# Two-layer conditioned transformer block with neighbourhood attention, convolution, and feed-forward layers

A Trainium2 kernel in Tile, and a series of changes to it. Each change is traced through the code, then its result is given.

The kernel keeps most activations channel-major in [128, 512] tiles drawn from a pool of 76 SBUF slots, and accumulates matmuls in eight PSUM banks. Most fp32 matmul operands are split into a high and a low part, and `mm3` issues three matmuls per such product. The attention loop is a software pipeline over 32 head-and-block steps: a turn codes scores, exponentials, scaling, transposes and output matmuls for different steps. The generators `keys` and `conv_norm` and the queues `lv` and `lg` are stepped inside the same turns, so the generator yields decide in which turn an instruction is coded. The framework tracks every tile access and inserts the waits between engines; a slot or bank returns after the last coded access of its tile.

## The inputs

The reference program's inputs, by name, type and shape:

~~~text
x: float32 [1, 512, 1024]
c: float32 [1, 1024]
ctx: float32 [1, 256, 1024]
c_ctx: float32 [1024]
ada_w: float32 [1, 1024, 6144]
ada_b: float32 [1, 6144]
norm1_g: float32 [1, 1024]
w_in: float32 [1, 1024, 2560]
na_rpb: float32 [1, 8, 15, 31]
sg_norm_g: float32 [1, 256]
sg_norm_b: float32 [1, 256]
sg_w: float32 [1, 4, 128, 128]
sg_b: float32 [1, 4, 128]
cv_w: float32 [1, 31, 256]
cv_b: float32 [1, 256]
cv_norm_g: float32 [1, 256]
cv_norm_b: float32 [1, 256]
w_out: float32 [1, 1024, 1024]
norm2_g: float32 [1, 1024]
ffn_w_up: float32 [1, 1024, 5632]
ffn_conv_w: float32 [1, 3, 2816]
ffn_conv_b: float32 [1, 2816]
ffn_w_down: float32 [1, 2816, 1024]
final_norm_g: float32 [1024]
norm_mix_pre_2: float32 [1, 1024]
w_in_2: float32 [1, 1024, 5120]
conv_mix_w_2: float32 [1, 3, 512]
w_att_branch_2: float32 [1, 512, 1024]
w_conv_branch_2: float32 [1, 512, 1024]
w_out_2: float32 [1, 1024, 1024]
norm_mix_post_2: float32 [1, 1024]
norm_ffn_pre_2: float32 [1, 1024]
w_up_2: float32 [1, 1024, 5632]
conv_ffn_w_2: float32 [1, 3, 5632]
w_down_2: float32 [1, 2816, 1024]
norm_ffn_post_2: float32 [1, 1024]
~~~

## The kernel

This version passes the check below. Parts that the changes do not touch are left out, as marked.

~~~python
import itertools
from contextlib import ExitStack
import numpy as np
import concourse.bass as bass
import concourse.tile as tile
from concourse import mybir
from concourse._compat import with_exitstack
F32 = mybir.dt.float32
F32R = mybir.dt.float32r
AF = mybir.ActivationFunctionType
ALU = mybir.AluOpType
AX = mybir.AxisListType
P = 128
T = 512
D = 1024
KD = D // P
CTX = 256
NEG = -1e30
EPS = 1e-6
FF = 2816
KF = FF // P
ATT_W = 512
KEY0 = (0, 64, 192, 256)
PAT = (0, 1, 1, 2)
def _chan(v):
    v = np.asarray(v)
    return np.ascontiguousarray(v.reshape(-1, P).T)
_PARAMS = {}
def _param_table():
    at, out = 0, {}
    for name, n in (
        ("ada_b", 48), ("norm1_g", 8), ("norm2_g", 8), ("final_norm_g", 8),
        ("cv_b", 2), ("cv_norm_g", 2), ("cv_norm_b", 2), ("cv_w", 62), ("ffn_conv_w", 66),
        ("ffn_conv_b", 22), ("norm_mix_pre_2", 8), ("norm_mix_post_2", 8), ("norm_ffn_pre_2", 8),
        ("norm_ffn_post_2", 8), ("conv_mix_w_2", 12), ("conv_ffn_w_2", 132),
# ... lines 36 to 39 left out
PCOL, NPCOL = _param_table()
def _bias_index():
    qc, qr = np.arange(16)[:, None], np.arange(8)[None, :]
    kc, kr = np.arange(32)[:, None], np.arange(8)[None, :]
    out = np.empty((P, 3, 256), np.int64)
    for pat, (b, a) in enumerate(((0, 0), (1, 8), (3, 32))):
        qcol = (16 * b + qc + 0 * qr).reshape(-1)
        qrow = (0 * qc + qr).reshape(-1)
# ... lines 48 to 57 left out
    f32 = np.float32
    parts = []
    for name, (_, n) in PCOL.items():
        a = g[name]
        if name in ("cv_w", "ffn_conv_w", "conv_mix_w_2", "conv_ffn_w_2"):
            a = a[0]
            parts.append(a.reshape(a.shape[0], -1, P).transpose(2, 1, 0).reshape(P, n))
        else:
            parts.append(_chan(a.reshape(-1)))
    out = {"params": np.concatenate(parts, 1)}
    sgb = g["sg_b"][0]
    out["rows"] = np.concatenate(
        [
            np.broadcast_to(g["sg_norm_g"].reshape(1, 256), (P, 256)),
            np.broadcast_to(g["sg_norm_b"].reshape(1, 256), (P, 256)),
            np.repeat(sgb[0:2], 64, axis=0),
            np.repeat(sgb[2:4], 64, axis=0),
        ],
        1,
    )
    out["sg_wT"] = g["sg_w"][0].transpose(2, 0, 1).reshape(P, 512)
    rpb = np.concatenate([g["na_rpb"][0].reshape(8, -1), np.full((8, 1), NEG, f32)], 1)
    out["rpb"] = rpb[:, _bias_index()]
    out["ada_wT"] = g["ada_w"][0].T
    out["c_rows"] = np.concatenate([g["c"].reshape(1, D), g["c_ctx"].reshape(1, D)], 1).reshape(4, T)
    out["xT"] = g["x"][0].T
    out["xTc"] = g["x"][0].reshape(8, 64, D).transpose(2, 1, 0).reshape(D, T)
    out["ctxT"] = g["ctx"][0].T
    for name in ("w_in", "w_out", "ffn_w_up", "ffn_w_down", "w_in_2", "w_att_branch_2",
                 "w_conv_branch_2", "w_out_2", "w_up_2", "w_down_2"):
        out[name] = g[name][0]
    return {k: np.ascontiguousarray(v) for k, v in out.items()}
NSLOT = 76
YY = (1, 2, 1)
CNN = 18
NP = ()
SP = (7, 7, 7, 7)
AHEAD = 2
HALF = (slice(0, 256), slice(256, 512))
@with_exitstack
def program(ctx: ExitStack, tc: tile.TileContext, A, outT):
    nc = tc.nc
    V, S, G, PE = nc.vector, nc.scalar, nc.gpsimd, nc.tensor
    def pool(name, bufs, space=None, stack=ctx):
        kw = {"space": space} if space else {"reuse_waits": "tile"}
        return stack.enter_context(tc.tile_pool(name=name, bufs=bufs, **kw))
    ps = pool("ps", 8, bass.MemoryType.PSUM)
    cp = pool("const", 1)
    sm = pool("small", 2)
    wraw_p, whi_p, wlo_p = pool("wraw", 3), pool("whi", 4), pool("wlo", 4)
    sl = pool("slots", NSLOT)
    ctx.enter_context(tc.manual_schedule())
    def bank(name="bank", cols=T):
        return ps.tile([P, cols], F32, tag="b", name=name, padded_shape=[P, T])
    def slot(dt=F32, name="slot", cols=T):
        t = sl.tile([P, T], dt, tag="s", name=name)
        return t if cols == T else t[:, :cols]
    def pair(name, cols=T):
        return slot(F32R, name + "_hi", cols), slot(F32R, name + "_lo", cols)
    def mm3(out, lhs, rhs, start, stop, **kw):
        PE.matmul(out, lhs[0], rhs[0], start=start, stop=False, **kw)
        PE.matmul(out, lhs[0], rhs[1], start=False, stop=False, **kw)
        PE.matmul(out, lhs[1], rhs[0], start=False, stop=stop, **kw)
    def split(hi, lo, src, scale=None, eng=None):
        if scale is None:
            S.activation(hi, src, AF.Copy)
            (eng or V).tensor_sub(lo, src, hi)
        else:
            S.activation(hi, src, AF.Copy, scale=scale)
            V.scalar_tensor_tensor(lo, src, scale, hi, op0=ALU.mult, op1=ALU.subtract)
    class Stream:
        def __init__(self):
            self.pieces, self.units, self.raw, self.got, self.owed = [], [], [], [], []
            self.limit = 1 << 30
        def load(self, p):
            while len(self.raw) <= min(p, len(self.pieces) - 1):
                w, k0, nk, c0, ncol = self.pieces[len(self.raw)]
                raw = wraw_p.tile([P, 2048], F32, tag="wraw", name="wraw")[:, : nk * ncol]
                raw = raw.rearrange("p (k n) -> p k n", n=ncol)
                nc.sync.dma_start(raw, w[k0 * P : (k0 + nk) * P, c0 : c0 + ncol].rearrange("(k p) n -> p k n", p=P))
                self.raw.append(raw)
        def hi(self, u):
            while len(self.got) <= min(u, len(self.units) - 1):
# ... lines 141 to 144 left out
                hi = whi_p.tile([P, 1024], F32R, tag="whi", name="whi")
                lo = wlo_p.tile([P, 1024], F32R, tag="wlo", name="wlo")
# ... lines 147 to 150 left out
        def lo(self):
            while self.owed:
                l, src, h = self.owed.pop(0)
                V.tensor_sub(l, src, h)
        def early(self, u):
            return max(u, min(u + AHEAD, self.limit))
        def need(self, u):
            if len(self.got) <= min(self.early(u), len(self.units) - 1):
                self.hi(self.early(u))
            if self.owed:
                self.lo()
            return self.got[u]
    ws = Stream()
    class Proj:
        def __init__(self, w, c0, nk, ncol=256, wide=False):
            self.nk, self.at = nk, {}
            first = len(ws.pieces)
            segs = [(k0, min(8, nk - k0)) for k0 in range(0, nk, 8)]
            ws.pieces += [(w, k0, n, c0, ncol) for k0, n in segs]
            if wide:
# ... lines 171 to 176 left out
            for m in range(0, ncol // P, per):
                for s, (k0, n) in enumerate(segs):
                    for k in range(n):
                        for q in range(per):
                            self.at[m + q, k0 + k] = (len(ws.units), k, q * P)
                    ws.units.append((first + s, slice(0, n), slice(m * P, (m + per) * P)))
        def part(self, m, k, n=P):
            u, kk, c = self.at[m, k]
            return [t[:, kk, c : c + n] for t in ws.need(u)]
    def tile_gen(pj, m, acts, b, ts=slice(0, T), ks=None):
        for n, k in enumerate(ks or range(pj.nk)):
            mm3(b[:, ts], pj.part(m, k), [a[:, ts] for a in acts[k]], n == 0, n == pj.nk - 1)
            yield 3
    def tiles(pj, ms, acts, evac):
        for m in ms:
            b = bank()
            yield from tile_gen(pj, m, acts, b)
            ws.hi(ws.early(pj.at[m, pj.nk - 1][0] + 1))
            evac(m, b)
            ws.lo()
            tick()
    def run(gen):
        for _ in gen:
            pass
    def take(gen, n):
        for _ in range(n):
            if next(gen, None) is None:
                return
    class Later:
        def __init__(self):
            self.todo, self.rate, self.due = [], 0.0, 0.0
        def add(self, cost, fn, *a):
            self.todo.append((cost, fn, a))
        def tick(self, part=1.0):
            self.due += self.rate * part
            while self.todo and self.due >= self.todo[0][0]:
                cost, fn, a = self.todo.pop(0)
                self.due -= cost
                fn(*a)
            if not self.todo:
                self.due = 0.0
        def rest(self):
            self.until(0)
        def until(self, left):
            while len(self.todo) > left:
                _, fn, a = self.todo.pop(0)
                fn(*a)
    lv, lg = Later(), Later()
    ada_sums, ada_ends = [], []
    def tick(part=1.0):
        while ada_ends:
            ada_end(*ada_ends.pop(0))
        while ada_sums:
            ada_sum()
        lv.tick(part)
        lg.tick(part)
    def rsqrt_col(ssq, n, pre=None):
        def col(name):
            return sm.tile([P, 4], F32, tag=name, name=name)[:, :n]
# ... lines 236 to 243 left out
        r = col("rr")
        V.reciprocal(r, s)
        t = col("rt")
        V.tensor_mul(t, r, r)
# ... lines 248 to 252 left out
    def sqrt_table():
        S.activation(warm, ones, AF.Sqrt)
    def col_sums(parts, blocks):
        b = bank("sums", cols=len(blocks))
        for i, blk in enumerate(blocks):
            for j, a in enumerate(parts):
                PE.matmul(b[:, i : i + 1], a[:, blk * P : (blk + 1) * P], ones,
                          start=(j == 0), stop=(j == len(parts) - 1))
        return b
    def bcast(col, n):
        b = bank("bc", cols=n * P)
        for i in range(n):
            PE.matmul(b[:, i * P : (i + 1) * P], col[:, i : i + 1].to_broadcast([P, P]), ident,
                      start=True, stop=True)
        return b
# ... lines 268 to 276 left out
    def qk_proj(hp):
        return Proj(w2, hp * P, 8, P), Proj(w2, 512 + hp * P, 8, P)
    p_qk = [None] * 4
    p_cv = [None] * 2
    def cv_proj(j):
        return [Proj(w2, c + 256 * j, 8) for c in (2048, 2560, 1536)]
# ... lines 283 to 299 left out
    for k in range(KD):
# ... lines 301 to 303 left out
        if k == 0:
            crow = slot(name="crow")
            S.dma_start(crow[0:4, :], A["c_rows"])
            par = cp.tile([P, NPCOL], F32, name="par")
            S.dma_start(par, A["params"])
    def pc(name, i, n=1):
        a = PCOL[name][0]
        return par[:, a + i : a + i + n]
    ones = cp.tile([P, 1], F32, name="ones")
    G.memset(ones, 1.0)
    ident = cp.tile([P, P], F32, name="ident")
# ... lines 315 to 317 left out
    warm = cp.tile([P, 1], F32, name="warm")
    S.activation(warm, ones, AF.Silu)
    mod = cp.tile([P, 48], F32, name="mod")
    modc = cp.tile([P, 16], F32, name="modc")
    def silu_row(i):
        b = bank("c")
        PE.matmul(b, ident[0:4, i : i + 1].to_broadcast([4, P]), crow[0:4, :], start=True, stop=True)
        t = slot(name="srow")
        S.activation(t, b, AF.Silu)
        return t
    def ada_raw(j):
        out = [slot(name="ada") for _ in range(2)]
        for q in range(2):
            nc.sync.dma_start(out[q], A["ada_wT"][j * P : (j + 1) * P, q * T : (q + 1) * T])
        return out
    def ada_part(raw, j, q, vec, dst):
        init = dst[:, j : j + 1] if q else pc("ada_b", j)
        V.tensor_tensor_reduce(slot(name="adaj"), raw[q], srow[2 * vec + q], 1.0, init,
                               op0=ALU.mult, op1=ALU.add, accum_out=dst[:, j : j + 1])
# ... lines 337 to 352 left out
    gs = cp.tile([P, 8], F32, name="gs")
# ... lines 354 to 358 left out
    def first_w(p):
        wr = wraw_p.tile([P, 2048], F32, tag="wraw", name="wraw")[:, : 2 * NF * P].rearrange("p (k n) -> p k n", k=2)
        nc.sync.dma_start(wr, w_in[p * 256 : (p + 1) * 256, W0 : W0 + NF * P].rearrange("(k p) n -> p k n", p=P))
        for kk in range(2):
            fw[2 * p + kk] = wr[:, kk, :]
    def first_mod(k, parts=range(4)):
        for p in parts:
            j = KD + k if p < 2 else k
            ada_part(raws[j], j, p % 2, 0, mod)
        if 3 in parts:
            first_gs(k)
    def first_gs(k):
        V.scalar_tensor_tensor(gs[:, k : k + 1], mod[:, KD + k : KD + k + 1], 1.0, pc("norm1_g", k), op0=ALU.add, op1=ALU.mult)
    def first_split(k):
        wr = fw[k]
        hi = whi_p.tile([P, 1024], F32R, tag="whi", name="whi")[:, : NF * P]
        lo = wlo_p.tile([P, 1024], F32R, tag="wlo", name="wlo")[:, : NF * P]
        S.activation(hi, wr, AF.Copy)
        G.tensor_sub(lo, wr, hi)
        fw[k] = hi, lo
    def first_h(k):
        h[k] = pair("h")
        g_, s_ = gs[:, k : k + 1], mod[:, k : k + 1]
        S.activation(h[k][0], xs[k], AF.Identity, scale=g_, bias=s_)
        S.activation(xs[k], xs[k], AF.Identity, scale=g_, bias=s_)
    def first_mm(k):
        V.tensor_sub(h[k][1], xs[k], h[k][0])
        hi, lo = fw.pop(k)
        for m in range(NF):
            mm3(first[m], (hi[:, m * P : (m + 1) * P], lo[:, m * P : (m + 1) * P]), h[k], k == 0, k == KD - 1)
# ... lines 389 to 428 left out
    gmean = cp.tile([P, 2], F32, name="gmean")
# ... lines 430 to 432 left out
    center = cp.tile([P, P], F32, name="center")
# ... lines 434 to 437 left out
    def by_row(ap):
        return ap.rearrange("p (c r) -> p r c", r=8)
    def rows_of(ap):
        return ap.rearrange("p (r c) -> p r c", r=8)
    sig, vg, u = [None] * 2, [None] * 2, [None] * 2
    ag = [None] * 2
    JG = 11
# ... lines 445 to 447 left out
    modg = sm.tile([P, 2, 2 * KD - JG], F32, tag="modg", name="modg", bufs=1)
    def modc_mul(js):
        out = []
        for j in js:
            for q in range(2):
                t = slot(name="modt")
                G.tensor_mul(t, raws[j][q], srow[2 + q])
                out.append((j, q, t))
        return out
    def modc_sum(ts):
        for j, q, t in ts:
            S.activation(t, t, AF.Copy, accum_out=modg[:, q, j - JG : j - JG + 1])
    lv.rate = 3.2
    def first_out():
        for m in range(2):
            sig[m] = slot(name="sig")
            S.activation(rows_of(sig[m]), by_row(first[4 + m]), AF.Sigmoid)
            ag[m] = slot(name="ag")
            V.tensor_mul(rows_of(ag[m]), by_row(first[2 + m]), rows_of(sig[m]))
        for m in range(2):
            vg[m] = slot(name="vg")
            S.activation(rows_of(vg[m]), by_row(first[m]), AF.Gelu_apprx_tanh)
    def evac_u(m, b):
        u[m] = slot(name="u")
        S.activation(rows_of(u[m]), by_row(b), AF.Gelu_apprx_tanh)
    qp, kp, kcp = [None] * 4, [None] * 4, [None] * 4
    def evac_q(i, b):
        qp[i] = pair("q")
        split(*qp[i], b, scale=0.125)
    mg0 = modc_mul(range(JG, JG + 3))
    first_out()
# ... lines 479 to 492 left out
    rc_ = rsqrt_col(col_sums((cacc, csq), (0, 1)), 2)
    sgp = pair("sg")
    split(*sgp, sgw, eng=G)
    mg1 = modc_mul(range(JG + 3, 2 * KD))
    mv = sm.tile([P, 8], F32, tag="mv", name="mv", bufs=1)
# ... lines 498 to 510 left out
    for i in range(4):
        st = sm.tile([P, 6], F32, tag="st", name="st")
        V.bn_stats(st, vt_[i])
        V.bn_aggr(mv[:, 2 * i : 2 * i + 2], st)
    sd = sm.tile([P, 4], F32, tag="sd", name="sd")
    V.tensor_scalar_add(sd, mv.rearrange("p (i s) -> p s i", s=2)[:, 1, :], EPS)
    S.activation(sd, sd, AF.Sqrt)
    V.reciprocal(sd, sd)
    vn = []
    for i in range(4):
# ... lines 521 to 528 left out
    def make_hc():
# ... lines 530 to 532 left out
        V.tensor_add(modc[:, JG:], modg[:, 0, :], modg[:, 1, :])
        V.tensor_add(modc[:, JG:], modc[:, JG:], pc("ada_b", JG, 2 * KD - JG))
        gsc = cp.tile([P, 8], F32, name="gsc")
        V.scalar_tensor_tensor(gsc, modc[:, 8:16], 1.0, pc("norm1_g", 0, 8), op0=ALU.add, op1=ALU.mult)
        for k in range(KD):
            t = slot(F32R, "hc")
            hc.append((t[:, :CTX], t[:, CTX:]))
            g_, s_ = gsc[:, k : k + 1], modc[:, k : k + 1]
            S.activation(hc[k][0], cs[k], AF.Identity, scale=g_, bias=s_)
            G.tensor_scalar(cs[k], cs[k], g_, s_, op0=ALU.mult, op1=ALU.add)
            V.tensor_sub(hc[k][1], cs[k], hc[k][0])
# ... lines 544 to 557 left out
    NV = 21
    conv = []
    def tap(m, i):
        o = slice(max(0, 15 - i), min(T, T + 15 - i))
        return o, ag[m][:, o.start + i - 15 : o.stop + i - 15], pc("cv_w", m * 31 + i)
    def tap_v(m, i, acc, start):
        o, src, w = tap(m, i)
        if start:
            V.tensor_scalar(acc, src, w, pc("cv_b", m), op0=ALU.mult, op1=ALU.add)
        else:
            V.scalar_tensor_tensor(acc[:, o], src, w, acc[:, o], op0=ALU.mult, op1=ALU.add)
    def tap_g(m, i, acc):
        o, src, w = tap(m, i)
        t = slot(name="tapt")
        G.tensor_scalar(t[:, o], src, w, 0.0, op0=ALU.mult, op1=ALU.add)
        G.tensor_add(acc[:, o], acc[:, o], t[:, o])
    n_mods = len(lv.todo)
    for m in range(2):
        acc, accg = slot(name="cacc"), slot(name="cacg")
        order = [15] + [i for i in range(31) if i != 15]
        for n, i in enumerate(order[:NV]):
            lv.add(0.66, tap_v, m, i, acc, n == 0)
        lg.add(0.2, lambda a: G.memset(a, 0.0), accg)
# ... lines 581 to 584 left out
    def ada_get(j):
        ada_live[j] = ada_raw(j)
    def ada_vec(j, q):
        ada_part(ada_live[j], j, q, 0, mod)
        if q:
            del ada_live[j]
    def ada_pool(j, q):
        t = slot(name="modt")
        G.tensor_mul(t, ada_live[j][q], srow[q])
        if q:
            del ada_live[j]
        ada_sums.append((j, q, t))
    def ada_sum():
        j, q, t = ada_sums.pop(0)
        a = adag[j % 4]
        S.activation(t, t, AF.Copy, accum_out=a[:, q : q + 1])
        if q:
            ada_ends.append((j, a))
    def ada_end(j, a):
        V.scalar_tensor_tensor(mod[:, j : j + 1], a[:, 0:1], pc("ada_b", j), a[:, 1:2], op0=ALU.add, op1=ALU.add)
    adag = [cp.tile([P, 2], F32, name=f"adag{i}") for i in range(4)]
    def ada_queue(js, later, fn, cost):
        for j in js:
            for q in range(2):
                later.add(cost, fn, j, q)
    n_later = len(lv.todo) - n_mods
    lv.rate, lg.rate = 3.0, 2.6
    pa = ExitStack()
    bp = pool("bias", 2, stack=pa)
    biases = {}
    def load_bias(hd):
        t = bp.tile([P, 4, 256], F32, tag="bias", name="bias")
        nc.sync.dma_start(t[:, 0:3, :], A["rpb"][hd])
        G.memset(t[:, 3, :], 0.0)
        biases[hd] = t
    vt = [pair(f"v{i}") for i in range(4)]
    vc = [pair(f"vc{i}") for i in range(2)]
    vs = [pair(f"vs{i}") for i in range(3)]
    def v_tile(pj, half, src, i, dst):
        cols = slice(256 * half, 256 * half + 256)
        b = bank("v", cols=256)
        for k in range(KD):
            mm3(b, [src[k][q][:, i * P : (i + 1) * P] for q in range(2)], pj.part(0, k, 256), k == 0, k == KD - 1)
        split(dst[0][:, cols], dst[1][:, cols], b)
        tick(0.5)
    for i in range(4):
        if i == 1:
            make_hc()
        v_tile(p_v[0], 0, h, i, vt[i])
        split(*vn[i], vt_[i])
    for i in range(2):
        v_tile(p_v[0], 0, hc, i, vc[i])
    for i in range(4):
        v_tile(p_v[1], 1, h, i, vt[i])
        if i in (0, 2):
            gating(i // 2)
    for i in range(3):
        for q in range(2):
            G.tensor_scalar(vs[i][q][0:64, :], vt[i][q][64:128, :], 1.0, 0.0, op0=ALU.mult, op1=ALU.add)
            G.tensor_scalar(vs[i][q][64:128, :], vt[i + 1][q][0:64, :], 1.0, 0.0, op0=ALU.mult, op1=ALU.add)
    for i in range(2):
        v_tile(p_v[1], 1, hc, i, vc[i])
    del vn, sgp, vg, vt_, xs, mg0, mg1, xsq, srow[2:]
    cs.clear()
    load_bias(0)
    def keys():
        for i in range(4):
            b, bc_ = bank("k"), bank("kc", cols=CTX)
            for k in range(KD):
                w_ = p_k[i // 2].part(i % 2, k)
                mm3(b, w_, h[k], k == 0, k == KD - 1)
                mm3(bc_, w_, hc[k], k == 0, k == KD - 1)
                yield 6
            kp[i] = pair("k")
            split(*kp[i], b)
            t = slot(F32R, "kc")
            kcp[i] = (t[:, :CTX], t[:, CTX:])
            split(*kcp[i], bc_)
            tick(1.5)
        h.clear()
        hc.clear()
    cat = [pair(f"cat{i}") for i in range(4)] + [None] * 4
    NA, LAG, OUT = 32, 2, 5
    AG, AV, FETCH = 8, 4, 8
    st_e, st_t, st_p, st_o = {}, {}, {}, {}
    def att_scores(n):
        hd, blk = divmod(n, 4)
        hp, j = divmod(hd, 2)
        r = slice(64 * j, 64 * j + 64)
        qs = slice(blk * P, (blk + 1) * P)
        ks = slice(KEY0[blk], KEY0[blk] + 256)
        s = bank("s")
        q2 = [t[r, qs] for t in qp[hp]]
        mm3(s[:, :256], q2, [t[r, ks] for t in kp[hp]], True, True)
        mm3(s[:, 256:], q2, [t[r, :] for t in kcp[hp]], True, True)
        return s
    def att_exp(n, s):
        hd, blk = divmod(n, 4)
        e = slot(name="e")
        nm = sm.tile([P, 1], F32, tag="nm", name="nm", bufs=4)
        pat = PAT[blk]
        V.tensor_tensor_reduce(e.rearrange("p (a b) -> p a b", a=2), s.rearrange("p (a b) -> p a b", a=2),
                               biases[hd][:, pat :: 3 - pat, :], -1.0, 3e38, op0=ALU.add, op1=ALU.min, accum_out=nm)
        den = sm.tile([P, 1], F32, tag="den", name="den", bufs=4)
        S.activation(e, e, AF.Exp, bias=nm, scale=-1.0, accum_out=den)
        st_e[n] = [e, den]
    def att_norm(n):
        e, den = st_e[n]
        rd = sm.tile([P, 1], F32, tag="rd", name="rd", bufs=4)
        V.reciprocal(rd, den)
        if n % 4 in NP:
            G.tensor_scalar(e, e, rd, 0.0, op0=ALU.mult, op1=ALU.add)
        else:
            S.activation(e, e, AF.Copy, scale=rd)
    def att_turn(n):
        e, _ = st_e.pop(n)
        pt = bank("pt")
        for c in range(4):
            PE.transpose(pt[:, c * P : (c + 1) * P], e[:, c * P : (c + 1) * P], ident)
        st_t[n] = pt
    def att_hi(n):
        st_p[n] = pair("pt")
        S.activation(st_p[n][0], st_t[n], AF.Copy)
    def att_lo(n):
        V.tensor_sub(st_p[n][1], st_t.pop(n), st_p[n][0])
    def att_out(n):
        hd, blk = divmod(n, 4)
        vsl = slice(hd * 64, hd * 64 + 64)
        if blk == 0:
            st_o[hd] = bank("o")
        p_ = st_p.pop(n)
        for c, v_ in enumerate((vt[:2], vs[:2], vs[1:], vt[2:])[blk] + vc):
            mm3(st_o[hd][0:64, blk * P : (blk + 1) * P], [t[:, vsl] for t in v_],
                [t[:, c * P : (c + 1) * P] for t in p_], blk == 0 and c == 0, blk == 3 and c == 3, skip_group_check=True)
    def att_done(n):
        hd, blk = divmod(n, 4)
        if blk == 3:
            hp, j = divmod(hd, 2)
            r = slice(64 * j, 64 * j + 64)
            split(*[rows_of(t[r, :]) for t in cat[hp]], by_row(st_o.pop(hd)[0:64, :]))
    lv.rate, lg.rate = 0.5, 1.3
    rsv = sm.tile([P, 16], F32, tag="rsv", name="rsv", bufs=1)
    rsr = sm.tile([P, 16], F32, tag="rsr", name="rsr", bufs=1)
    rst = sm.tile([P, 16], F32, tag="rst", name="rst", bufs=1)
    cen = []
    def conv_norm():
        for i in range(2):
            cat[4 + i] = pair(f"cat{4 + i}")
            split(*cat[4 + i], sgo[i], eng=G)
        for m in range(2):
            acc, accg = conv[m]
            V.tensor_add(acc, acc, accg)
        for _ in range(YY[0]):
            yield 1
        for m in range(2):
            b = bank("center")
            PE.matmul(b, center, conv[m][0], start=True, stop=True)
            yield 1
            t = slot(name="cen")
            S.activation(t, b, AF.Copy)
            s2 = slot(name="sq")
            G.tensor_mul(s2, t, t)
            cen.append(t)
            for _ in range(YY[1]):
                yield 1
            vb = bank("var", cols=8)
            for i in range(4):
                PE.matmul(vb[:, 2 * i : 2 * i + 2], s2[:, i * P : (i + 1) * P], gmean, start=True, stop=True)
            V.tensor_scalar_add(rsv[:, 8 * m : 8 * m + 8], vb, EPS)
            yield 1
        S.activation(rsr, rsv, AF.Ln)
        S.activation(rsr, rsr, AF.Exp, scale=-0.5)
        yield 1
        V.tensor_mul(rst, rsr, rsr)
        V.tensor_mul(rst, rst, rsv)
        V.tensor_scalar(rst, rst, -0.5, 1.5, op0=ALU.mult, op1=ALU.add)
        V.tensor_mul(rsr, rsr, rst)
        for m in range(2):
            wide = slot(name="wide")
            V.tensor_copy(wide.rearrange("p (g c) -> p g c", c=64), rsr[:, 8 * m : 8 * m + 8].unsqueeze(2).to_broadcast([P, 8, 64]))
            yield 1
            for _ in range(YY[2]):
                yield 1
            b = bank("rsb")
            for i in range(4):
                PE.matmul(b[:, i * P : (i + 1) * P], wide[:, i * P : (i + 1) * P], ident, start=True, stop=True)
            yield 1
            V.tensor_mul(cen[m], cen[m], b)
        ts = [slot(name="silu") for _ in range(2)]
        for m in range(2):
            S.activation(cen[m], cen[m], AF.Identity, scale=pc("cv_norm_g", m), bias=pc("cv_norm_b", m))
        yield 1
        for m in range(2):
            G.tensor_scalar(ts[m], cen[m], -1.0, 87.0, op0=ALU.mult, op1=ALU.min)
        yield 1
        for m in range(2):
            S.activation(ts[m], ts[m], AF.Exp)
        yield 1
        for m in range(2):
            V.tensor_scalar_add(ts[m], ts[m], 1.0)
            V.reciprocal(ts[m], ts[m])
        yield 1
        for m in range(2):
            G.tensor_mul(cen[m], cen[m], ts[m])
        yield 1
        yield 1
        for m in range(2):
            cat[6 + m] = pair(f"cat{6 + m}")
            split(*cat[6 + m], cen[m])
    kg = keys()
    take(kg, KD + 1)
    cn = conv_norm()
    ada_g, ada_v = (range(16, 16 + AG), range(32, 40 - AV)), (range(40 - AV, 40), range(16 + AG, 32))
    fetch = [j for g, v in itertools.zip_longest(ada_g[0], ada_v[0]) for j in (g, v) if j is not None]
    fetch += [*ada_g[1], *ada_v[1]]
    ada_queue(ada_g[0], lg, ada_pool, 1.3)
    ada_queue(ada_v[0], lv, ada_vec, 0.62)
    CN = NA - CNN
    ko_out = (4, 5, 0, 1, 2, 6, 7, 3)
    begun = []
    S.activation(warm, ones, AF.Ln)
    for n in range(NA + 7):
        if n < NA:
            if n % 4 == 0 and n < NA - 4:
                load_bias(n // 4 + 1)
            while kp[n // 8] is None:
                take(kg, 1)
            s = att_scores(n)
        if 0 <= n - LAG < NA:
            att_turn(n - LAG)
        take(kg, 1)
        if 0 <= n - 1 < NA:
            att_norm(n - 1)
        if n < NA:
            att_exp(n, s)
        if 0 <= n - LAG < NA:
            att_hi(n - LAG)
        if 0 <= n - LAG - 1 < NA:
            att_lo(n - LAG - 1)
        if 0 <= n - OUT < NA:
            att_out(n - OUT)
        if 0 <= n - OUT - 1 < NA:
            att_done(n - OUT - 1)
        take(kg, 2 if n < 6 else 1)
        if n == NA - 22:
            lg.rate = 1.0
        if n == CN:
            lv.until(2 * AV)
            lg.until(2 * AG)
        if n >= CN:
            take(cn, 1)
        if n >= FETCH and fetch:
            ada_get(fetch.pop(0))
        if n >= NA:
            q = (n - NA) % 3
            if q == 0 and len(begun) < 2:
                b = bank()
                begun.append((tile_gen(p_out[0], len(begun), cat, b, ks=ko_out), b))
            if n < NA + 6:
                take(begun[-1][0], 2 if q < 2 else 1)
        tick()
    pa.close()
    def ended_by_norm(pjs, late, acts, evac, square, chain, follow=None, between=None, begun=(), after=None):
        nk = pjs[0].nk
        acc = slot(name="ssq")
        whole = 8 - late
        def early(m, b, i0):
            i = i0 + m
            evac(i, b, slice(0, T))
            t = acc if i == 0 else slot(name="sq")
            square(i, t, b, slice(0, T))
            if i:
                G.tensor_add(acc, acc, t)
        for i, (g, b) in enumerate(begun):
            run(g)
            early(i, b, 0)
            tick()
        for i in range(len(begun), whole):
            run(tiles(pjs[i // 2], (i % 2,), acts, lambda m, b: early(i % 2, b, i - i % 2)))
        if between:
            between()
        sqrt_table()
        ends = {i: (bank(), slot(name="sq")) for i in range(whole, 8)}
        def half(ts):
            for i in range(whole, 8):
                b, t = ends[i]
                yield from tile_gen(pjs[i // 2], i % 2, acts, b, ts)
                evac(i, b, ts)
                square(i, t, b, ts)
        def sums(hf):
            return rsqrt_col(col_sums([acc] + [ends[i][1] for i in range(whole, 8)], (2 * hf, 2 * hf + 1)), 2)
# ... lines 876 to 906 left out
    def ffn_up(pjs, late_args, acts, evac_a, evac_b, between=None, begun=(), after=None, start=None):
        bs = [bank() for _ in range(4)]
        def pair_gen(q, ts):
            gens = [tile_gen(pjs[0][q], m, acts, bs[2 * q + m], ts) for m in range(2)]
            for _ in zip(*gens):
                yield 6
        def follow(ts):
            return pair_gen(0, ts), pair_gen(1, ts)
        ws.limit = pjs[0][1].at[1, 0][0]
        ended_by_norm(*late_args, follow, between, begun, after)
        def rest():
            for j in range(1, KF // 2):
                for pj, ev in zip(pjs[j], (evac_a, evac_b)):
                    yield from tiles(pj, (0, 1), acts, lambda m, b: ev(2 * j + m, b))
        g = rest()
        if start:
            start(g)
        for n, b in enumerate(bs):
            (evac_b if n > 1 else evac_a)(n % 2, b)
            take(g, SP[n])
# ... lines 927 to 931 left out
    gs2 = cp.tile([P, 8], F32, name="gs2")
    h2 = [None] * 8
    def evac_y(i, b, ts):
        V.scalar_tensor_tensor(x1[i][:, ts], b[:, ts], mod[:, 16 + i : 17 + i], x1[i][:, ts], op0=ALU.mult, op1=ALU.add)
    def square_y(i, t, b, ts):
        S.activation(t[:, ts], x1[i][:, ts], AF.Square)
    def chain_y(hf, ts, rb):
        for k in range(8):
            if hf == 0:
                h2[k] = pair("h2")
            t = slot(name="xr", cols=256)
            V.scalar_tensor_tensor(t, x1[k][:, ts], gs2[:, k : k + 1], rb, op0=ALU.mult, op1=ALU.mult)
            S.activation(h2[k][0][:, ts], t, AF.Identity, bias=mod[:, 24 + k : 25 + k])
            if k:
                chain_lo(k - 1, tp, ts)
            tp = t
            yield k + 1
        chain_lo(7, tp, ts)
    def chain_lo(k, t, ts):
        V.scalar_tensor_tensor(h2[k][1][:, ts], t, mod[:, 24 + k : 25 + k], h2[k][0][:, ts], op0=ALU.add, op1=ALU.subtract)
    act = [None] * KF
    gate = {}
    def evac_g(i, b):
        t = slot(name="cv")
        w = [pc("ffn_conv_w", 3 * i + n) for n in range(3)]
        S.activation(t, b, AF.Identity, scale=w[1], bias=pc("ffn_conv_b", i))
        ws.lo()
        V.scalar_tensor_tensor(t[:, 1:], b[:, : T - 1], w[0], t[:, 1:], op0=ALU.mult, op1=ALU.add)
        V.scalar_tensor_tensor(t[:, : T - 1], b[:, 1:], w[2], t[:, : T - 1], op0=ALU.mult, op1=ALU.add)
        gate[i] = t
    def evac_up(i, b):
        t = gate.pop(i)
        S.activation(t, t, AF.Silu)
        V.tensor_mul(t, t, b)
        act[i] = pair("act")
        split(*act[i], t, eng=G)
    def between():
        lv.rest()
        lg.rest()
        tick(0)
        tick(0)
        V.scalar_tensor_tensor(gs2, mod[:, 32:40], 1.0, pc("norm2_g", 0, 8), op0=ALU.add, op1=ALU.mult)
        fetch.extend(range(42, 48))
        ada_get(40)
# ... lines 976 to 978 left out
    def ada_next(j, q):
        ada_vec(j, q)
        if q and fetch:
            ada_get(fetch.pop(0))
# ... lines 983 to 986 left out
    lv.rate, lg.rate = 2.2, 4.4
    ffn_up(p_up, (p_out, 2, cat, evac_y, square_y, chain_y), h2, evac_g, evac_up, between, begun)
    lv.rest()
    gg = cp.tile([P, 8], F32, name="gg")
    V.tensor_mul(gg, pc("final_norm_g", 0, 8), pc("norm_mix_pre_2", 0, 8))
    hb = [None] * 8
    acca, accb = slot(name="acca"), slot(name="accb")
    tail_sq = []
    def evac_d(i, b):
        V.scalar_tensor_tensor(x1[i], b, mod[:, 40 + i : 41 + i], x1[i], op0=ALU.mult, op1=ALU.add)
        hb[i] = pair("hb")
        split(*hb[i], x1[i], scale=gg[:, i : i + 1])
        for acc, sc_ in ((acca, 1.0), (accb, pc("final_norm_g", i))):
            t = acc if i == 0 else slot(name="sq")
            S.activation(t, x1[i], AF.Square, scale=sc_)
            if 0 < i < 7:
                G.tensor_add(acc, acc, t)
# ... lines 1004 to 1009 left out
    act = [None] * KF
    v2 = [pair(f"v2{i}") for i in range(4)]
    rab = cp.tile([P, 4], F32, name="rab")
    R8 = cp.tile([P, 8], F32, name="R8")
    R = slot(name="R")
    def values(half, bs):
        for k in range(KD):
            w_ = p_v2[half].part(0, k, 256)
            for i in range(4):
                mm3(bs[i], [hb[k][q][:, i * P : (i + 1) * P] for q in range(2)], w_, k == 0, k == KD - 1)
                yield 3
    def values_out(half, bs):
        cols = slice(256 * half, 256 * half + 256)
        for i in range(4):
            split(v2[i][0][:, cols], v2[i][1][:, cols], bs[i], scale=rab[:, i : i + 1])
    bs0, bs1 = ([bank("v2", cols=256) for _ in range(4)] for _ in range(2))
    g0, g1 = values(0, bs0), values(1, bs1)
# ... lines 1027 to 1030 left out
    ra2 = sm.tile([P, 4], F32, tag="ra2", name="ra2")
# ... lines 1032 to 1041 left out
    for k in range(KD):
        V.scalar_tensor_tensor(x1[k], x1[k], pc("final_norm_g", k), rfb, op0=ALU.mult, op1=ALU.mult)
    values_out(1, bs1)
    masks = slot(F32R, "masks")
# ... lines 1046 to 1053 left out
    def evac_q2(hp, b):
        qs2[hp] = pair("q2")
        split(*qs2[hp], b)
    def evac_k2(hp, b):
        t = slot(name="kf")
        V.tensor_mul(t, b, R)
        ks2[hp] = pair("k2")
        split(*ks2[hp], t, eng=G)
    def qk_gen(hp):
        pq, pk = p_qk[hp]
        yield from tiles(pq, (0,), hb, lambda m, b: evac_q2(hp, b))
        yield from tiles(pk, (0,), hb, lambda m, b: evac_k2(hp, b))
    ycf = [None] * 4
    uu = {}
    def evac_cc(i, b):
        uu[i] = slot(name="cc")
        V.tensor_mul(uu[i], b, R)
    def evac_cx(i, b):
        t = slot(name="cx")
        V.tensor_mul(t, b, R)
        G.tensor_mul(uu[i], uu[i], t)
    def evac_cb(i, b):
        w = [pc("conv_mix_w_2", 3 * i + n) for n in range(3)]
        t = slot(name="cy")
        a = uu.pop(i)
        S.activation(t, a, AF.Copy, scale=w[2])
        V.scalar_tensor_tensor(t[:, 1:], a[:, : T - 1], w[1], t[:, 1:], op0=ALU.mult, op1=ALU.add)
        V.scalar_tensor_tensor(t[:, 2:], a[:, : T - 2], w[0], t[:, 2:], op0=ALU.mult, op1=ALU.add)
        V.tensor_mul(t, t, b)
        G.tensor_mul(t, t, R)
        ycf[i] = t
    def conv_gen(j):
        for pj, f in zip(p_cv[j], (evac_cc, evac_cx, evac_cb)):
            yield from tiles(pj, (0, 1), hb, lambda m, b: f(2 * j + m, b))
    ga, gc = {}, {}
    def evac_gate(d, i, b):
        d[i] = slot(name="gate")
        V.tensor_mul(d[i], b, R)
        S.activation(d[i], d[i], AF.Sigmoid)
    def beside():
        for g in (qk_gen(1), qk_gen(2), qk_gen(3), conv_gen(0), conv_gen(1)):
            yield from g
        yield from tiles(p_mg[0][0][0], (0, 1), hb, lambda m, b: evac_gate(ga, m, b))
    run(qk_gen(0))
    fl = beside()
    o2 = [pair(f"o2{i}") for i in range(4)]
    sw, swp, swt, so = {}, {}, {}, {}
    def st_scores(n):
# ... lines 1102 to 1113 left out
        keep, beta = slot(name="keep", cols=nk), slot(name="beta", cols=nk)
        S.activation(keep, z, AF.Sigmoid, scale=R8[:, 4 + b : 5 + b])
        S.activation(beta, z, AF.Sigmoid, scale=R8[:, b : b + 1])
        sw[n] = keep, beta
    def st_weights(n):
        keep, beta = sw[n]
        nk = beta.shape[1]
        V.tensor_tensor_scan(keep[:, ::-1], keep[:, ::-1], keep[:, ::-1], 1.0, ALU.mult, ALU.bypass)
        V.tensor_mul(beta[:, : nk - 1], beta[:, : nk - 1], keep[:, 1:])
        sw[n] = beta
    def st_turn(n):
        b = 3 - n % 4
        w_ = sw.pop(n)
        pt = bank("wT", cols=(b + 1) * P)
        for c in range(b + 1):
            PE.transpose(pt[:, c * P : (c + 1) * P], w_[:, c * P : (c + 1) * P], ident)
        swp[n] = pt
    def st_hi(n):
        pt = swp[n]
        swt[n] = pair("wt", pt.shape[1])
        S.activation(swt[n][0], pt, AF.Copy)
    def st_lo(n):
        V.tensor_sub(swt[n][1], swp.pop(n), swt[n][0])
# ... lines 1137 to 1146 left out
    def st_done(n):
        hd, b = divmod(n, 4)
        if b == 3:
            hp, j = divmod(hd, 2)
            r = slice(64 * j, 64 * j + 64)
            split(*[t[r, :] for t in o2[hp]], so.pop(hd)[0:64, :])
    take(fl, 4)
    L2 = 3
# ... lines 1155 to 1174 left out
    run(fl)
    yc = [pair("yc") for _ in range(4)]
    for i in range(4):
        split(*yc[i], ycf[i], eng=G)
    mg = [None] * 8
    def evac_ya(i, b):
        V.tensor_mul(ga[i], ga[i], b)
    def evac_yc(i, b):
        g_ = gc.pop(i)
        V.tensor_mul(g_, g_, b)
        a_ = ga.pop(i)
        V.tensor_add(a_, a_, g_)
        mg[i] = pair("mg")
        split(*mg[i], a_)
    for j in range(2):
        pa_, pya, pcg, pyc = p_mg[j]
# ... lines 1191 to 1200 left out
    def evac_o(i, b, ts):
        if of[i] is None:
            of[i] = slot(name="of")
        S.activation(of[i][:, ts], b[:, ts], AF.Copy, scale=pc("norm_mix_post_2", i))
    def square_o(i, t, b, ts):
        S.activation(t[:, ts], b[:, ts], AF.Square)
    def chain_o(hf, ts, rb):
        for k in range(8):
            if hf == 0:
                h2[k] = pair("h2")
            o_ = of[k][:, ts]
            V.tensor_mul(o_, o_, rb)
# ... lines 1213 to 1218 left out
    def chain_o2(k, ts):
        g_ = pc("norm_ffn_pre_2", k)
        S.activation(h2[k][0][:, ts], x1[k][:, ts], AF.Copy, scale=g_)
        V.scalar_tensor_tensor(h2[k][1][:, ts], x1[k][:, ts], g_, h2[k][0][:, ts], op0=ALU.mult, op1=ALU.subtract)
    def squares(hf):
        ts = HALF[hf]
        for k in range(8):
            t = acc3 if k == 0 else last3 if k == 7 else slot(name="sq", cols=256)
            t = t[:, ts] if k in (0, 7) else t
            S.activation(t, x1[k][:, ts], AF.Square)
            if 0 < k < 7:
                G.tensor_add(acc3[:, ts], acc3[:, ts], t)
    R3 = slot(name="R3")
    def start(g):
        take(g, 4)
        r3 = rsqrt_col(col_sums((acc3, last3), range(4)), 4)
        take(g, 4)
        S.activation(R3, bcast(r3, 4), AF.Copy)
# ... lines 1237 to 1247 left out
    def evac_g2(i, b):
        gl[i] = conv3(KF + i, b)
    def evac_a2(i, b):
        S.activation(gl[i], gl[i], AF.Gelu_apprx_tanh)
        t = conv3(i, b)
        V.tensor_mul(t, t, gl.pop(i))
        act[i] = pair("act")
        split(*act[i], t, eng=G)
    ffn_up(p_up2, (p_out2, 2, mg, evac_o, square_o, chain_o), h2, evac_g2, evac_a2, after=squares, start=start)
    fo = [None] * 8
    def evac_f(i, b, ts):
        if fo[i] is None:
            fo[i] = slot(name="fo")
        S.activation(fo[i][:, ts], b[:, ts], AF.Copy, scale=pc("norm_ffn_post_2", i))
    def chain_f(hf, ts, rb):
        for k in range(8):
            o_ = fo[k][:, ts]
            V.tensor_mul(o_, o_, rb)
            (G if k % 2 else V).tensor_add(o_, o_, x1[k][:, ts])
            nc.sync.dma_start(outT[k * P : (k + 1) * P, ts], o_)
            yield k + 1
    ended_by_norm(p_down2, 1, act, evac_f, square_o, chain_f)
def kernel(**inputs):
# ... lines 1271 to 1274 left out
    aps = {
        n: nc.dram_tensor(f"in_{n}", a.shape, mybir.dt.from_np(a.dtype), kind="ExternalInput").ap()
        for n, a in arrays.items()
    }
    outT = nc.dram_tensor("out_T", (D, T), F32, kind="ExternalOutput").ap()
# ... lines 1280 to 1284 left out
~~~

## The check

Each version is built for the chip and then run in the instruction-level simulator with its race detector on. The run must end, and the outputs must be finite and agree with the reference within bounds. A version can fail by a data race (a PSUM bank conflict among them), a semaphore race, a deadlock, NaN or inf, wrong values, a read of memory that it has not written, or a refusal by the build. The simulator fills memory that was never written with NaN and refuses most reads of bytes that still belong to an earlier tile. Tile gives a tile its slot at its first write; tiles of one tag take their slots in the order in which the code first writes them, while other ready work may be reordered; a deadlock over slots is found when the kernel is built.

## Change 1, to the kernel above

~~~diff
--- before.py
+++ after.py
@@ -88,9 +88,7 @@
         out[name] = g[name][0]
     return {k: np.ascontiguousarray(v) for k, v in out.items()}
 NSLOT = 76
-YY = (1, 2, 1)
-CNN = 18
-NP = ()
+NP = (0, 1, 2, 3)
 SP = (7, 7, 7, 7)
 AHEAD = 2
 HALF = (slice(0, 256), slice(256, 512))
@@ -734,8 +732,7 @@
         for m in range(2):
             acc, accg = conv[m]
             V.tensor_add(acc, acc, accg)
-        for _ in range(YY[0]):
-            yield 1
+        yield 1
         for m in range(2):
             b = bank("center")
             PE.matmul(b, center, conv[m][0], start=True, stop=True)
@@ -745,8 +742,8 @@
             s2 = slot(name="sq")
             G.tensor_mul(s2, t, t)
             cen.append(t)
-            for _ in range(YY[1]):
-                yield 1
+            yield 1
+            yield 1
             vb = bank("var", cols=8)
             for i in range(4):
                 PE.matmul(vb[:, 2 * i : 2 * i + 2], s2[:, i * P : (i + 1) * P], gmean, start=True, stop=True)
@@ -763,34 +760,15 @@
             wide = slot(name="wide")
             V.tensor_copy(wide.rearrange("p (g c) -> p g c", c=64), rsr[:, 8 * m : 8 * m + 8].unsqueeze(2).to_broadcast([P, 8, 64]))
             yield 1
-            for _ in range(YY[2]):
-                yield 1
             b = bank("rsb")
             for i in range(4):
                 PE.matmul(b[:, i * P : (i + 1) * P], wide[:, i * P : (i + 1) * P], ident, start=True, stop=True)
             yield 1
             V.tensor_mul(cen[m], cen[m], b)
-        ts = [slot(name="silu") for _ in range(2)]
-        for m in range(2):
-            S.activation(cen[m], cen[m], AF.Identity, scale=pc("cv_norm_g", m), bias=pc("cv_norm_b", m))
-        yield 1
-        for m in range(2):
-            G.tensor_scalar(ts[m], cen[m], -1.0, 87.0, op0=ALU.mult, op1=ALU.min)
-        yield 1
-        for m in range(2):
-            S.activation(ts[m], ts[m], AF.Exp)
-        yield 1
-        for m in range(2):
-            V.tensor_scalar_add(ts[m], ts[m], 1.0)
-            V.reciprocal(ts[m], ts[m])
-        yield 1
-        for m in range(2):
-            G.tensor_mul(cen[m], cen[m], ts[m])
-        yield 1
-        yield 1
-        for m in range(2):
-            cat[6 + m] = pair(f"cat{6 + m}")
-            split(*cat[6 + m], cen[m])
+    def conv_end(m):
+        S.activation(cen[m], cen[m], AF.Silu, scale=pc("cv_norm_g", m), bias=pc("cv_norm_b", m))
+        cat[6 + m] = pair(f"cat{6 + m}")
+        split(*cat[6 + m], cen[m])
     kg = keys()
     take(kg, KD + 1)
     cn = conv_norm()
@@ -799,7 +777,7 @@
     fetch += [*ada_g[1], *ada_v[1]]
     ada_queue(ada_g[0], lg, ada_pool, 1.3)
     ada_queue(ada_v[0], lv, ada_vec, 0.62)
-    CN = NA - CNN
+    CN = NA - 18
     ko_out = (4, 5, 0, 1, 2, 6, 7, 3)
     begun = []
     S.activation(warm, ones, AF.Ln)
@@ -819,6 +797,8 @@
             att_exp(n, s)
         if 0 <= n - LAG < NA:
             att_hi(n - LAG)
+        if n in (NA, NA + 1):
+            conv_end(n - NA)
         if 0 <= n - LAG - 1 < NA:
             att_lo(n - LAG - 1)
         if 0 <= n - OUT < NA:
@@ -831,7 +811,7 @@
         if n == CN:
             lv.until(2 * AV)
             lg.until(2 * AG)
-        if n >= CN:
+        if CN <= n < NA:
             take(cn, 1)
         if n >= FETCH and fetch:
             ada_get(fetch.pop(0))
~~~

The change ends conv_norm after the cen scaling, moves SiLU into a new conv_end using AF.Silu at n = NA and NA + 1, fixes the yield counts, and moves the att_norm scaling to G. Two things are to be checked: whether cn runs to its end within the turns CN <= n < NA, and whether cat[6] and cat[7] are written before any tile_gen over ko_out reads them.

`conv_norm` now holds 14 yields: 1 before the center loop, 4 per `m` inside it, 1 after the `AF.Exp`, and 2 per `m` around `wide` and `rsb`. Fifteen calls of `take(cn, 1)` finish it, at turns 14 to 28 with `CN = NA - 18`. The test `CN <= n < NA` offers 18 turns, so both multiplies into `cen[m]` are coded by turn 28.

`conv_end(n - NA)` fills `cat[6]` at turn 32 and `cat[7]` at turn 33. The first tile generator is stepped 2, 2 and 1 times at turns 32 to 34, the second likewise at 35 to 37, which covers 4, 5, 0, 1, 2 of `ko_out`. These two generators reach entries 6 and 7 only in `run(g)` after the loop, and the tracked dependency makes those matmuls wait for both writes of `split`.

The scaling on G touches `e` and `rd`, which are SBUF tiles, so the engine's lack of a PSUM port does not matter. It is coded one turn before `att_turn` reads `e`.

Verdict: it passes the check.

Result: the version passed the check.

## Change 2, on top of change 1

~~~diff
--- before.py
+++ after.py
@@ -662,7 +662,7 @@
         h.clear()
         hc.clear()
     cat = [pair(f"cat{i}") for i in range(4)] + [None] * 4
-    NA, LAG, OUT = 32, 2, 5
+    NA, LAG, OUT = 32, 3, 6
     AG, AV, FETCH = 8, 4, 8
     st_e, st_t, st_p, st_o = {}, {}, {}, {}
     def att_scores(n):
~~~

The change raises LAG from 2 to 3 and OUT from 5 to 6, so each attention block is transposed and multiplied one turn later. Two things are to be checked: whether the slots pool can hold the additional live e tile without a circular wait, and whether att_done(31) still runs inside range(NA + 7) and before cat[3] is read.

`att_exp(n, s)` writes `e`, and `att_turn(n - LAG)` reads it last, three turns later and earlier in its turn. Three `e` tiles now have a reader ahead, where two had. `OUT - LAG` stays 3, so at most four `pt` pairs are live, at most 8 slots. At turn 30 the printed tiles are these: `e` and `pt` 11, `qp[3]`, `kp[3]`, `kcp[3]` 5, `vt`, `vc`, `vs` 18, five `cat` pairs 10, `cen` and `srow` 4. `ada_get` has fetched 44 tiles; 23 are read, leaving 21 and one `modt`. That is at most 70 of 76.

While `keys` holds `h` and `hc`, turns 2 to 5 hold no more attention tiles than before, because pairs start later. The extra tile counts from turn 6, when `keys` has coded the last reads of 12 `h` and `hc` tiles. Each first write gets its slot from readers coded before it.

`att_done(n - OUT - 1)` reaches 31 at turn 38, the last of `range(NA + 7)`. `cat[3]` ends `ko_out`; five steps per tile in the loop stop before it, and `run(g)` reads it afterwards.

Verdict: it passes the check.

Result: the version passed the check.

## Change 3, on top of change 2

~~~diff
--- before.py
+++ after.py
@@ -88,6 +88,8 @@
         out[name] = g[name][0]
     return {k: np.ascontiguousarray(v) for k, v in out.items()}
 NSLOT = 76
+YY = (1, 2, 1)
+CNN = 20
 NP = (0, 1, 2, 3)
 SP = (7, 7, 7, 7)
 AHEAD = 2
@@ -732,7 +734,8 @@
         for m in range(2):
             acc, accg = conv[m]
             V.tensor_add(acc, acc, accg)
-        yield 1
+        for _ in range(YY[0]):
+            yield 1
         for m in range(2):
             b = bank("center")
             PE.matmul(b, center, conv[m][0], start=True, stop=True)
@@ -742,8 +745,8 @@
             s2 = slot(name="sq")
             G.tensor_mul(s2, t, t)
             cen.append(t)
-            yield 1
-            yield 1
+            for _ in range(YY[1]):
+                yield 1
             vb = bank("var", cols=8)
             for i in range(4):
                 PE.matmul(vb[:, 2 * i : 2 * i + 2], s2[:, i * P : (i + 1) * P], gmean, start=True, stop=True)
@@ -760,15 +763,30 @@
             wide = slot(name="wide")
             V.tensor_copy(wide.rearrange("p (g c) -> p g c", c=64), rsr[:, 8 * m : 8 * m + 8].unsqueeze(2).to_broadcast([P, 8, 64]))
             yield 1
+            for _ in range(YY[2]):
+                yield 1
             b = bank("rsb")
             for i in range(4):
                 PE.matmul(b[:, i * P : (i + 1) * P], wide[:, i * P : (i + 1) * P], ident, start=True, stop=True)
             yield 1
             V.tensor_mul(cen[m], cen[m], b)
-    def conv_end(m):
-        S.activation(cen[m], cen[m], AF.Silu, scale=pc("cv_norm_g", m), bias=pc("cv_norm_b", m))
-        cat[6 + m] = pair(f"cat{6 + m}")
-        split(*cat[6 + m], cen[m])
+        neg = sm.tile([P, 4], F32, tag="neg", name="neg", bufs=1)
+        for n, name in enumerate(("cv_norm_g", "cv_norm_b")):
+            G.tensor_scalar(neg[:, 2 * n : 2 * n + 2], pc(name, 0, 2), -1.0, 0.0, op0=ALU.mult, op1=ALU.add)
+        yield 1
+        for m in range(2):
+            t = slot(name="silu")
+            S.activation(t, cen[m], AF.Exp, scale=neg[:, m : m + 1], bias=neg[:, 2 + m : 3 + m])
+            S.activation(cen[m], cen[m], AF.Identity, scale=pc("cv_norm_g", m), bias=pc("cv_norm_b", m))
+            yield 1
+            V.tensor_scalar_add(t, t, 1.0)
+            V.reciprocal(t, t)
+            yield 1
+            G.tensor_mul(cen[m], cen[m], t)
+            yield 1
+            yield 1
+            cat[6 + m] = pair(f"cat{6 + m}")
+            split(*cat[6 + m], cen[m])
     kg = keys()
     take(kg, KD + 1)
     cn = conv_norm()
@@ -777,7 +795,7 @@
     fetch += [*ada_g[1], *ada_v[1]]
     ada_queue(ada_g[0], lg, ada_pool, 1.3)
     ada_queue(ada_v[0], lv, ada_vec, 0.62)
-    CN = NA - 18
+    CN = NA - CNN
     ko_out = (4, 5, 0, 1, 2, 6, 7, 3)
     begun = []
     S.activation(warm, ones, AF.Ln)
@@ -797,8 +815,6 @@
             att_exp(n, s)
         if 0 <= n - LAG < NA:
             att_hi(n - LAG)
-        if n in (NA, NA + 1):
-            conv_end(n - NA)
         if 0 <= n - LAG - 1 < NA:
             att_lo(n - LAG - 1)
         if 0 <= n - OUT < NA:
@@ -811,7 +827,7 @@
         if n == CN:
             lv.until(2 * AV)
             lg.until(2 * AG)
-        if CN <= n < NA:
+        if n >= CN:
             take(cn, 1)
         if n >= FETCH and fetch:
             ada_get(fetch.pop(0))
~~~

The change replaces conv_end with a SiLU inside conv_norm, built from AF.Exp, an add, a reciprocal and a multiply, starts cn two turns earlier and steps it through the loop's end. Two things are to be checked: whether t stays finite from AF.Exp through V.reciprocal for every cen value, and whether cn writes cat[6] and cat[7] before p_out's matmuls read them.

After `V.tensor_mul(cen[m], cen[m], b)`, `cen[m]` holds the normalized value x. `neg` holds the negated gain and offset, so `S.activation(t, cen[m], AF.Exp, ...)` computes exp(-(g*x + b)) into an fp32 tile. The largest fp32 number, 3.4e38, is e to the 88.7. The printed kernel codes `-1.0, 87.0, op0=ALU.mult, op1=ALU.min` ahead of its own `AF.Exp`; here the scaled value enters the exponential directly.

An element with g*x + b below -88.7 therefore leaves the activation of `cen[m]` as inf. That happens at turn 29 for `m` = 0 or turn 33 for `m` = 1, before `V.tensor_scalar_add(t, t, 1.0)` and `V.reciprocal(t, t)` run, so `t` is not finite for every `cen` value. In IEEE arithmetic 1/(inf + 1) is 0, the right limit for SiLU; what is broken is the check's rule against inf.

The second place holds. The generator has 25 yields; from `CN` = 12 it fills `cat[6]` at turn 33 and `cat[7]` at turn 37. `p_out` reads both in `run(g)`, after turn 38.

Verdict: it produces NaN or inf.

Result: the version produced NaN or inf.

~~~text
NonfiniteError: dt.float32@cen_2321_set:[[512, 128], [1, 512]]_acted has 1 nonfinite elements, 0.00152587890625%
~~~

## Change 4, on top of change 2

~~~diff
--- before.py
+++ after.py
@@ -88,6 +88,8 @@
         out[name] = g[name][0]
     return {k: np.ascontiguousarray(v) for k, v in out.items()}
 NSLOT = 76
+YY = (1, 2, 1)
+CNN = 20
 NP = (0, 1, 2, 3)
 SP = (7, 7, 7, 7)
 AHEAD = 2
@@ -742,8 +744,8 @@
             s2 = slot(name="sq")
             G.tensor_mul(s2, t, t)
             cen.append(t)
-            yield 1
-            yield 1
+            for _ in range(YY[1]):
+                yield 1
             vb = bank("var", cols=8)
             for i in range(4):
                 PE.matmul(vb[:, 2 * i : 2 * i + 2], s2[:, i * P : (i + 1) * P], gmean, start=True, stop=True)
@@ -760,6 +762,8 @@
             wide = slot(name="wide")
             V.tensor_copy(wide.rearrange("p (g c) -> p g c", c=64), rsr[:, 8 * m : 8 * m + 8].unsqueeze(2).to_broadcast([P, 8, 64]))
             yield 1
+            for _ in range(YY[2]):
+                yield 1
             b = bank("rsb")
             for i in range(4):
                 PE.matmul(b[:, i * P : (i + 1) * P], wide[:, i * P : (i + 1) * P], ident, start=True, stop=True)
@@ -777,7 +781,7 @@
     fetch += [*ada_g[1], *ada_v[1]]
     ada_queue(ada_g[0], lg, ada_pool, 1.3)
     ada_queue(ada_v[0], lv, ada_vec, 0.62)
-    CN = NA - 18
+    CN = NA - CNN
     ko_out = (4, 5, 0, 1, 2, 6, 7, 3)
     begun = []
     S.activation(warm, ones, AF.Ln)
@@ -811,7 +815,7 @@
         if n == CN:
             lv.until(2 * AV)
             lg.until(2 * AG)
-        if CN <= n < NA:
+        if n >= CN:
             take(cn, 1)
         if n >= FETCH and fetch:
             ada_get(fetch.pop(0))
~~~

The change starts cn at NA - 20, adds one yield per m after the wide copy, and steps cn on every turn from CN on, keeping conv_end. Two things are to be checked: whether conv_norm's last multiply into cen[m] comes before conv_end(m) at NA + m, and whether ada_live[j] is filled before each ada_pool or ada_vec that the earlier lv.until and lg.until bring forward.

`conv_norm` has 16 yields here: 1, then 4 per `m`, 1, and 3 per `m`. Its 17 calls run at turns 12 to 28. The multiply into `cen[0]` is coded in call 14, turn 25, and the one into `cen[1]` in call 17, turn 28. `conv_end(0)` and `conv_end(1)` come at turns 32 and 33, and the tracked read of `cen[m]` makes S wait for V. On later turns `next(gen, None)` gives None and `take` returns.

`ada_queue` appends 8 * 2 = 16 items to `lg` and 4 * 2 = 8 to `lv`, behind the convolution taps. `lg.until(2 * AG)` stops at 16 items left and `lv.until(2 * AV)` at 8, so only work ahead of them is brought forward. `ada_get` has filled 16, 36, 17 and 37 by turn 11.

After that each turn codes `ada_get` before `tick()`. Item 20 is fetched at turn 16 and lies behind 8 items costing 10.4, while turns 12 to 15 add 4.0 to `lg`. Item 39 is fetched at turn 15, behind 3.72, while turns 12 to 14 add 1.5 to `lv`. Each `ada_live[j]` is filled first.

Verdict: it passes the check.

Result: the version passed the check.

## Change 5, to the kernel above

~~~diff
--- before.py
+++ after.py
@@ -89,8 +89,8 @@
     return {k: np.ascontiguousarray(v) for k, v in out.items()}
 NSLOT = 76
 YY = (1, 2, 1)
-CNN = 18
-NP = ()
+CNN = 20
+NP = (0, 1, 2, 3)
 SP = (7, 7, 7, 7)
 AHEAD = 2
 HALF = (slice(0, 256), slice(256, 512))
@@ -664,7 +664,7 @@
         h.clear()
         hc.clear()
     cat = [pair(f"cat{i}") for i in range(4)] + [None] * 4
-    NA, LAG, OUT = 32, 2, 5
+    NA, LAG, OUT = 32, 3, 6
     AG, AV, FETCH = 8, 4, 8
     st_e, st_t, st_p, st_o = {}, {}, {}, {}
     def att_scores(n):
~~~

The change starts cn two turns earlier, moves every att_norm scaling from S to G, and raises LAG to 3 and OUT to 6. Two things are to be checked: whether the slots pool holds the longer-lived e tiles together with conv_norm's earlier tiles without a circular wait, and whether G's scaling of e is complete before att_turn transposes it.

With `LAG` 3 an `e` tile is read last three turns after its write, so three are live; `OUT - LAG` = 3 keeps four `pt` pairs. `CNN = 20` puts the `cat[4]` and `cat[5]` splits at turn 12 and the first write of `ts` at turn 29. At turn 30 the printed tiles are: `e` and `pt` 11, `qp[3]`, `kp[3]`, `kcp[3]` 5, `vt`, `vc`, `vs` 18, five `cat` pairs 10, `cen` and `ts` 4, `srow` 2. `ada_get` has fetched 44 tiles, 8 read through `lv` and 15 through `lg`, which leaves 21 and one `modt`. The sum is at most 72 of 76, so no first write needs a slot whose reader is coded behind it.

`att_norm(n - 1)` codes `G.tensor_scalar(e, e, rd, 0.0, ...)` one turn after the `AF.Exp`, and `att_turn` reads `e` two turns after that. The tracked write of `e` makes PE wait on G's completion. The GPSIMD page of the Trainium skill states that a Pool instruction completes only when all eight cores have finished and the data has landed in SBUF, so the transpose sees every scaled partition.

Verdict: it passes the check.

Result: the version passed the check.

## Change 6, on top of change 1

~~~diff
--- before.py
+++ after.py
@@ -88,7 +88,9 @@
         out[name] = g[name][0]
     return {k: np.ascontiguousarray(v) for k, v in out.items()}
 NSLOT = 76
-NP = (0, 1, 2, 3)
+YY = (1, 2, 1)
+CNN = 18
+NP = ()
 SP = (7, 7, 7, 7)
 AHEAD = 2
 HALF = (slice(0, 256), slice(256, 512))
@@ -732,7 +734,8 @@
         for m in range(2):
             acc, accg = conv[m]
             V.tensor_add(acc, acc, accg)
-        yield 1
+        for _ in range(YY[0]):
+            yield 1
         for m in range(2):
             b = bank("center")
             PE.matmul(b, center, conv[m][0], start=True, stop=True)
@@ -760,6 +763,8 @@
             wide = slot(name="wide")
             V.tensor_copy(wide.rearrange("p (g c) -> p g c", c=64), rsr[:, 8 * m : 8 * m + 8].unsqueeze(2).to_broadcast([P, 8, 64]))
             yield 1
+            for _ in range(YY[2]):
+                yield 1
             b = bank("rsb")
             for i in range(4):
                 PE.matmul(b[:, i * P : (i + 1) * P], wide[:, i * P : (i + 1) * P], ident, start=True, stop=True)
@@ -777,7 +782,7 @@
     fetch += [*ada_g[1], *ada_v[1]]
     ada_queue(ada_g[0], lg, ada_pool, 1.3)
     ada_queue(ada_v[0], lv, ada_vec, 0.62)
-    CN = NA - 18
+    CN = NA - CNN
     ko_out = (4, 5, 0, 1, 2, 6, 7, 3)
     begun = []
     S.activation(warm, ones, AF.Ln)
~~~

The change moves the att_norm scaling from G to S, takes two of conv_norm's yield counts from YY, and sets CN through CNN. Two things are to be checked: whether cn, with the added yields, finishes within CN <= n < NA so that conv_end reads final cen values, and whether S scales e before att_turn transposes it.

`YY` = (1, 2, 1) leaves the first yield count at 1 and adds one yield per `m` after `wide`, so `conv_norm` has 1 + 8 + 1 + 6 = 16 yields and ends on its 17th call. `CN = NA - CNN` is still 14, and turn 14 + 16 = 30 lies below `NA` = 32. The multiply into `cen[0]` falls in call 14 at turn 27, the one into `cen[1]` in call 17 at turn 30. `conv_end(0)` at turn 32 and `conv_end(1)` at turn 33 are coded after them, and S waits on V through the tracked access to `cen[m]`.

`NP = ()` makes `n % 4 in NP` false, so `att_norm` codes `S.activation(e, e, AF.Copy, scale=rd)`. For step k that is turn k + 1, while `att_turn` codes the transposes of `e` at turn k + 2 with `LAG` 2.

`rd` comes from `V.reciprocal(rd, den)`, and `den` from the accumulator of the `AF.Exp`; both are tracked tiles with four buffers. PE's read of `e` is held by a wait on S's write, so the transposes take scaled values.

Verdict: it passes the check.

Result: the version passed the check.

## Change 7, on top of change 2

~~~diff
--- before.py
+++ after.py
@@ -765,10 +765,23 @@
                 PE.matmul(b[:, i * P : (i + 1) * P], wide[:, i * P : (i + 1) * P], ident, start=True, stop=True)
             yield 1
             V.tensor_mul(cen[m], cen[m], b)
-    def conv_end(m):
-        S.activation(cen[m], cen[m], AF.Silu, scale=pc("cv_norm_g", m), bias=pc("cv_norm_b", m))
-        cat[6 + m] = pair(f"cat{6 + m}")
-        split(*cat[6 + m], cen[m])
+        neg = sm.tile([P, 4], F32, tag="neg", name="neg", bufs=1)
+        for n, name in enumerate(("cv_norm_g", "cv_norm_b")):
+            G.tensor_scalar(neg[:, 2 * n : 2 * n + 2], pc(name, 0, 2), -1.0, 0.0, op0=ALU.mult, op1=ALU.add)
+        yield 1
+        for m in range(2):
+            t = slot(name="silu")
+            S.activation(t, cen[m], AF.Exp, scale=neg[:, m : m + 1], bias=neg[:, 2 + m : 3 + m])
+            S.activation(cen[m], cen[m], AF.Identity, scale=pc("cv_norm_g", m), bias=pc("cv_norm_b", m))
+            yield 1
+            V.tensor_scalar(t, t, 1e30, 1.0, op0=ALU.min, op1=ALU.add)
+            V.reciprocal(t, t)
+            yield 1
+            G.tensor_mul(cen[m], cen[m], t)
+            yield 1
+            yield 1
+            cat[6 + m] = pair(f"cat{6 + m}")
+            split(*cat[6 + m], cen[m])
     kg = keys()
     take(kg, KD + 1)
     cn = conv_norm()
@@ -797,8 +810,6 @@
             att_exp(n, s)
         if 0 <= n - LAG < NA:
             att_hi(n - LAG)
-        if n in (NA, NA + 1):
-            conv_end(n - NA)
         if 0 <= n - LAG - 1 < NA:
             att_lo(n - LAG - 1)
         if 0 <= n - OUT < NA:
@@ -811,7 +822,7 @@
         if n == CN:
             lv.until(2 * AV)
             lg.until(2 * AG)
-        if CN <= n < NA:
+        if n >= CN:
             take(cn, 1)
         if n >= FETCH and fetch:
             ada_get(fetch.pop(0))
~~~

The change replaces conv_end with a SiLU inside conv_norm that uses AF.Exp with negated parameters, a minimum with 1e30, an add and a reciprocal, and steps cn through the loop's end. Two things are to be checked: whether cn, starting at NA - 18, writes cat[6] and cat[7] before p_out reads them, and whether t is finite for every cen value when V.reciprocal reads it.

`conv_norm` has 15 yields up to and including the one after `neg`, then 4 per `m`, 23 in all. From `CN` = 14 the split into `cat[6]` is coded in call 20 at turn 33, the one into `cat[7]` in call 24 at turn 37. The five loop steps of each `p_out` tile cover 4, 5, 0, 1, 2 of `ko_out`, and `run(g)` reads 6 and 7 after turn 38. This place holds.

`S.activation(t, cen[m], AF.Exp, ...)` with scale and bias from `neg` computes exp(-(g*x + b)) in fp32. The range ends at 3.4e38, e to the 88.7. The bound `1e30` stands in `V.tensor_scalar(t, t, 1e30, 1.0, op0=ALU.min, op1=ALU.add)`, one turn later and on the result. The printed kernel bounds the argument by `87.0` ahead of its exponential; here the argument enters unbounded.

An element with g*x + b below -88.7 makes the activation of `cen[m]` yield inf, before the minimum runs. In IEEE arithmetic the minimum gives 1e30 and a factor of 1e-30, so the product would be near 0; the check's rule against inf is what breaks.

Verdict: it produces NaN or inf.

Result: the version produced NaN or inf.

~~~text
NonfiniteError: dt.float32@cen_2408_set:[[512, 128], [1, 512]]_acted has 1 nonfinite elements, 0.00152587890625%
~~~

## Change 8, to the kernel above

~~~diff
--- before.py
+++ after.py
@@ -763,8 +763,6 @@
             wide = slot(name="wide")
             V.tensor_copy(wide.rearrange("p (g c) -> p g c", c=64), rsr[:, 8 * m : 8 * m + 8].unsqueeze(2).to_broadcast([P, 8, 64]))
             yield 1
-            for _ in range(YY[2]):
-                yield 1
             b = bank("rsb")
             for i in range(4):
                 PE.matmul(b[:, i * P : (i + 1) * P], wide[:, i * P : (i + 1) * P], ident, start=True, stop=True)
~~~

The change removes the YY[2] yields between the wide copy and the rsb matmuls in conv_norm, so later steps of cn come in earlier turns. Two things are to be checked: whether the rsb matmuls wait for V.tensor_copy into wide, and whether the earlier bank("rsb"), silu and cat tiles get their slots without a circular wait.

`wide` is written by `V.tensor_copy` in call 11 for `m` = 0 and call 13 for `m` = 1, turns 24 and 26. One `yield 1` remains, so the `rsb` matmuls are coded at turns 25 and 27. PE's read of `wide` is a tracked read of V's write, so the matmuls wait for the copy's completion in whichever turn they stand.

At turns 25 to 28 the banks are at most one `s`, two `pt`, two `o` and one `rsb`, 6 of 8; `keys` ended at turn 8. `ts` is first written at turn 29, two turns earlier. At turn 30 the printed slots are `e` and `pt` 10, `qp[3]`, `kp[3]`, `kcp[3]` 5, `vt`, `vc`, `vs` 18, `cat` 10, `cen` and `ts` 4, `srow` 2, and 22 from the `ada` fetches: 44 less 23 read, and one `modt`. That is at most 71 of 76.

`cat[6]` and `cat[7]` come in call 21 at turn 34. By then `ts` is last read at turn 32 and the query and key tiles at turn 31, all coded earlier, so no circle forms.

Verdict: it passes the check.

Result: the version passed the check.
